# A change to a kernel

A Trainium2 kernel in raw Bass. Each change is traced through the code before it is run; then its result is given, and at the end why.

## The inputs

From the reference program:

~~~python
D_MODEL = 1024
BATCH = 1
SEQ = 2048
DEPTH = 1
DEC_BATCH = 1
DEC_SEQ = 1024
PAST_LEN = 128
MIX_WIDTH = D_MODEL
A_HEADS = 4
A_HEAD_DIM = MIX_WIDTH // 8
A_WIDTH = A_HEADS * A_HEAD_DIM
B_GROUPS = 4
B_GROUP_DIM = MIX_WIDTH // 8
B_WIDTH = B_GROUPS * B_GROUP_DIM
POOL_WINDOWS = (2, 4, 8, 16)
D_FF = ((8 * D_MODEL // 3 + 255) // 256) * 256
EPS = 1e-6
kernel_name = 'hybrid_fourier_pool_encoder'
_drawn_inputs = setup_inputs
def setup_inputs(seed: int = 0) -> dict:
    key = jax.random.key(seed)
    ks = jax.random.split(key, 16)
    f32 = jnp.float32
    def nrm(k, shape, fan_in):
        return jax.random.normal(k, shape, f32) * (fan_in ** -0.5)
    return {
        'x_prompt': jax.random.normal(ks[0], (BATCH, SEQ, D_MODEL), f32),
        'x_sample': jax.random.normal(ks[1], (DEC_BATCH, DEC_SEQ, D_MODEL), f32),
        'norm1_g': 1.0 + 0.02 * jax.random.normal(ks[2], (DEPTH, D_MODEL), f32),
        'w_in': nrm(ks[3], (DEPTH, D_MODEL, MIX_WIDTH), D_MODEL),
        'w_fourier': nrm(ks[4], (DEPTH, A_HEADS, A_HEAD_DIM, A_HEAD_DIM), A_HEAD_DIM),
        'w_pool': nrm(ks[5], (DEPTH, B_GROUPS, B_GROUP_DIM, B_GROUP_DIM), B_GROUP_DIM),
        'pool_scale': 1.0 + 0.02 * jax.random.normal(ks[6], (DEPTH, B_WIDTH), f32),
        'w_out': nrm(ks[7], (DEPTH, MIX_WIDTH, D_MODEL), MIX_WIDTH),
        'norm2_g': 1.0 + 0.02 * jax.random.normal(ks[8], (DEPTH, D_MODEL), f32),
        'w_gate': nrm(ks[9], (DEPTH, D_MODEL, D_FF), D_MODEL),
        'w_up': nrm(ks[10], (DEPTH, D_MODEL, D_FF), D_MODEL),
        'w_down': nrm(ks[11], (DEPTH, D_FF, D_MODEL), D_FF),
        'normf_g': 1.0 + 0.02 * jax.random.normal(ks[12], (D_MODEL,), f32),
    }
def setup_inputs(seed=0):
    import zlib
    import numpy as np
    out = dict(_drawn_inputs(seed))
    spreads = {}
    factors = {'norm1_g': 4.09, 'pool_scale': 5.19, 'norm2_g': 13.121, 'normf_g': 8.335}
    for name, (base, spread) in spreads.items():
        noise = np.random.default_rng([zlib.crc32(name.encode()), seed]).standard_normal(out[name].shape)
        drawn = base * np.exp(spread * noise) if base else spread * noise
        out[name] = __import__('jax').numpy.asarray(drawn.astype(out[name].dtype))
    for name, factor in factors.items():
        out[name] = (out[name] * factor).astype(out[name].dtype)
    return out
~~~

## The kernel

This version passes the check below. Parts that the changes do not touch are left out, as marked.

~~~python
from contextlib import ExitStack
import numpy as np
import concourse.bass as bass
from concourse import mybir
F32 = mybir.dt.float32
F32R = mybir.dt.float32r
ALU = mybir.AluOpType
ACT = mybir.ActivationFunctionType
P = 128
D = 1024
KT = D // P
SEQS = (2048, 1024)
TOKENS = sum(SEQS)
HALF = 512
EPS = 1e-6
HEADS = 4
# ... lines 17 to 21 left out
DMA = 16
# ... lines 23 to 38 left out
def fourier_tables():
    places, width = table_places()
    table = np.zeros((P, width))
    def put(key, rows_by_cols):
        rows, cols = rows_by_cols.shape
        for t in range(rows // P):
            table[:, places[key] + t * cols:places[key] + (t + 1) * cols] = rows_by_cols[t * P:(t + 1) * P]
# ... lines 46 to 55 left out
    channel = np.concatenate([np.cos(angle), np.sin(angle)], axis=1) / np.sqrt(P)
    return table.astype(np.float32), channel.astype(np.float32)
# ... lines 58 to 66 left out
    lo = ctx.enter_context(nc.sbuf_tensor(f"{name}_lo", shape, F32R))
    return lo, nc.alloc_sbuf_tensor_at(f"{name}_raw", shape, F32, offset=at)
class Ahead:
    def __init__(self, nc, ctx):
# ... lines 71 to 85 stand in the diff
        self.tab_loaded = sem("tab_loaded")
        self.z_loaded = sem("zh_loaded0")
        self.w_out_loaded = [sem(f"wout_loaded{i}") for i in range(KT)]
        self.y_loaded = sem("y_loaded")
        at = nc.sbuf_usable_end // 32 * 32
        self.end = at
        at -= 4 * 4 * D
        self.z_out = sb("z_out", [P, 4, HALF], F32, self.end - 4 * 4 * HALF)
        self.zy1 = sb("zy1", [P, HEADS * SEQS[1]], F32, at)
        self.x1 = sb("x1", [P, 4, D], F32, at)
# ... lines 96 to 98 left out
        at = self.end - 2 * 4 * 4 * D
        self.h_out = sb("h_out", [P, 4, KT, P], F32, at)
        self.acc = sb("acc", [P, 8, D], F32, at)
        self.z_stored = [sem(f"z_stored{i}") for i in range(4)]
        self.y_stored = [sem(f"y_stored{i}") for i in range(2)]
        self.yb_stored = [sem(f"yb_stored{i}") for i in range(4)]
        self.x1_stored = [sem(f"x1_stored{i}") for i in range(4)]
        self.h_stored = [sem(f"h_stored{i}") for i in range(4)]
        sizes = {"h": 4 * KT * HALF, "w": 4 * D, "gain": 4 * KT}
# ... lines 108 to 113 left out
        for i in range(3):
            at -= sizes["w"]
            self.w_raw.append(sb(f"w_raw{i}", [P, D], F32, at))
# ... lines 117 to 120 left out
    def reserve_top(self, ctx, stage, size):
        ctx.enter_context(self.nc.sbuf_tensor(f"ahead_top_{stage}", [P, size // 4], F32, side="right"))
        assert self.nc.sbuf_top <= self.end - size
    def reserve(self, ctx, stage, above_tables):
        at = -(-self.nc.sbuf_base // 32) * 32
        assert at == self.bottom
        ctx.enter_context(self.nc.sbuf_tensor(f"ahead_{stage}", [P, (self.tables_bytes + above_tables) // 4], F32))
def three_products(pe, out, w_hi, w_lo, m_hi, m_lo, first, last):
    pe.matmul(out, w_hi, m_hi, start=first, stop=False)
    pe.matmul(out, w_hi, m_lo, start=False, stop=False)
    return pe.matmul(out, w_lo, m_hi, start=False, stop=last)
def refined_rstd(dve, chain, done, std, var, tmp, rstd):
    dve.reciprocal(tmp, std).then_inc(chain, 1)
    dve.wait_ge(chain, done + 1)
    dve.scalar_tensor_tensor(out=rstd, in0=tmp, scalar=-0.5, in1=tmp, op0=ALU.mult, op1=ALU.mult).then_inc(chain, 1)
    dve.wait_ge(chain, done + 2)
    dve.tensor_tensor(rstd, rstd, var, ALU.mult).then_inc(chain, 1)
# ... lines 138 to 144 stand in the diff
        ahead.reserve_top(ctx, "project_in", 4 * 4 * HALF)
        def sb(name, shape, dt=F32):
            return ctx.enter_context(nc.sbuf_tensor(name, shape, dt))
        def sem(name):
            return ctx.enter_context(nc.semaphore(name))
        w_hi = sb("win_hi", [P, KT, D], F32R)
        w_lo, w_raw = low_over_raw(nc, ctx, "win", [P, KT, D])
        xin = sb("xin", [P, 2, 4, D])
# ... lines 153 to 159 stand in the diff
        var = sb("var1", [P, 2, 4])
        std = sb("std1", [P, 2, 4])
        tmp = sb("tmp1", [P, 2, 4])
        rstd = sb("rstd1", [P, 2, 4])
        z_ps = [ctx.enter_context(nc.psum_tensor(f"z_ps{i}", [P, HALF], F32)) for i in range(4)]
        t_ps = [ctx.enter_context(nc.psum_tensor(f"t_ps{i}", [P, HALF], F32)) for i in range(4)]
# ... lines 166 to 170 left out
        w_ready = sem("win_ready")
# ... lines 172 to 175 left out
        xn_ready = sem("xn_ready1")
# ... lines 177 to 180 left out
        z_staged = sem("z_staged")
        z_stored = ahead.z_stored
        block = ctx.enter_context(nc.Block())
        @block.sync
        def _(sp):
# ... lines 186 to 191 stand in the diff
            sp.dma_start(gain[:, :], g1).then_inc(const_loaded, DMA)
# ... lines 193 to 207 stand in the diff
                first = isinstance(j, int) and j == 0
                if not first:
                    act.wait_ge(x_loaded[slot], n * DMA)
                for t in range(4):
# ... lines 212 to 215 left out
                    act.activation(junk[:, :], xin[:, slot, t, :], ACT.Square,
# ... lines 217 to 223 left out
            def stage_z(j, c, first=False):
                act.wait_ge(z_ready, j * KT + c + 1)
                if not (first and c < 4):
                    act.wait_ge(z_stored[c % 4], (j * 2 + c // 4) * DMA)
                act.activation(z_out[:, c % 4, :], z_ps[c % 4][:, :], ACT.Copy).then_inc(z_staged, 1)
            def step(j, n_next, slot, first=False):
                squares(j + 1, n_next, 1 - slot)
                before = 5 if first else 3
                for c in range(before):
                    stage_z(j, c, first)
                for k in range(max(KT - before, 4)):
                    for d in range(2 * k, min(2 * k + 2, KT)):
                        round_h(j + 1, 1 - slot, d)
                    if before + k < KT:
                        stage_z(j, before + k, first)
            squares(0, 0, 0)
            for d in range(KT):
                act.wait_ge(w_loaded[d], DMA)
                act.activation(w_hi[:, d, :], w_raw[:, d, :], ACT.Copy).then_inc(w_hi_done, 1)
# ... lines 243 to 252 left out
        def _(dve):
            def norm(j, slot):
                dve.wait_ge(squares_done, j * 4 + 4)
                dve.tensor_scalar(var[:, slot, :], sumsq[:, slot, :], 1.0 / D, EPS, ALU.mult, ALU.add).then_inc(var_ready, 1)
                dve.wait_ge(std_ready, j + 1)
                refined_rstd(dve, rstd_chain, j * 4, std[:, slot, :], var[:, slot, :], tmp[:, slot, :], rstd[:, slot, :])
                for t in range(4):
                    dve.tensor_scalar(xin[:, slot, t, :], xin[:, slot, t, :], rstd[:, slot, t:t + 1], None,
                                      ALU.mult).then_inc(xn_ready, 1)
            def rest_of_h(j, slot, d):
                dve.wait_ge(h_hi_done, j * KT + d + 1)
                dve.scalar_tensor_tensor(out=h_lo[:, slot, d, :], in0=t_ps[d % 4][:, :], scalar=gain[:, d:d + 1],
                                         in1=h_hi[:, slot, d, :].bitcast(F32), op0=ALU.mult,
                                         op1=ALU.subtract).then_inc(h_ready, 1)
            def step(j, slot):
                norm(j + 1, 1 - slot)
                for d in range(KT):
                    rest_of_h(j + 1, 1 - slot, d)
            norm(0, 0)
            dve.wait_ge(const_loaded, 2 * DMA)
            for d in range(KT):
                dve.wait_ge(w_hi_done, d + 1)
                dve.tensor_tensor(w_lo[:, d, :], w_raw[:, d, :], w_hi[:, d, :].bitcast(F32),
                                  ALU.subtract).then_inc(w_ready, 1)
                rest_of_h(0, 0, d)
            step(0, 0)
            with dve.Fori(0, (NJ - 2) // 2) as it:
                step(it * 2 + 1, 1)
                step(it * 2 + 2, 0)
        @block.tensor
        def _(pe):
            def transposes(j, slot, d, first=False):
                if d == 0:
                    pe.wait_ge(xn_ready, j * 4 + 4)
                if not (first and d < 4):
                    pe.wait_ge(h_ready, j * KT + d - 3)
                for t in range(4):
                    mm = pe.transpose(t_ps[d % 4][:, t * P:(t + 1) * P], xin[:, slot, t, d * P:(d + 1) * P], eye[:, :])
                mm.then_inc(transposed, 1)
            def product(slot, c, d):
                return three_products(pe, z_ps[c % 4][:, :], w_hi[:, d, c * P:(c + 1) * P], w_lo[:, d, c * P:(c + 1) * P],
                                      h_hi[:, slot, d, :], h_lo[:, slot, d, :], d == 0, d == KT - 1)
            def products(j, slot, c):
                pe.wait_ge(z_staged, j * KT + c - 3)
                for d in range(KT):
                    if c == 0:
                        pe.wait_ge(h_ready, j * KT + d + 1)
                    mm = product(slot, c, d)
                mm.then_inc(z_ready, 1)
            def step(j, slot, begin=0):
                before = 4 if begin else 2
                for c in range(begin, max(KT, before + 4)):
                    if c < KT:
                        products(j, slot, c)
                    if 0 <= c - before < 4:
                        transposes(j + 1, 1 - slot, 2 * (c - before))
                        transposes(j + 1, 1 - slot, 2 * (c - before) + 1)
# ... lines 310 to 312 left out
            for d in range(KT):
# ... lines 314 to 316 left out
                pe.wait_ge(w_ready, d + 1)
                for c in range(4):
                    mm = product(0, c, d)
                    if d == KT - 1:
                        mm.then_inc(z_ready, 1)
            step(0, 0, begin=4)
            with pe.Fori(0, (NJ - 2) // 2) as it:
                step(it * 2 + 1, 1)
# ... lines 325 to 337 stand in the diff
    NCOL = 4
    def plan(S):
        lv = levels(S)
# ... lines 341 to 358 left out
        for i, (f, part) in enumerate(tiles):
            M = next((M for M in lv if fold_at[M, part] <= f < fold_at[M, part] + M // 4 // P), BASE)
# ... lines 361 to 374 left out
    ch0 = [0, HEADS * len(plans[0]["groups"])]
    fold0 = [0, HEADS * plans[0]["folds"]]
    chain0 = [0, HEADS * plans[0]["chain"]]
    stage0 = [CREDIT, CREDIT + HEADS * plans[0]["stages"]]
    tok0 = [0, SEQS[0]]
    chunk0 = [0, HEADS * SEQS[0] // HALF]
# ... lines 381 to 384 left out
    BEGIN = 2
    PER_HEAD = len(chunks) // (2 * HEADS - BEGIN)
    def chunks_of(q, h):
        n = (q * HEADS + h - BEGIN) * PER_HEAD
        return range(n, n + PER_HEAD) if n >= 0 else range(0)
    RAW = TW // 4
    with ExitStack() as ctx:
        def sb(name, shape, dt=F32):
            return ctx.enter_context(nc.sbuf_tensor(name, shape, dt))
        def sem(name):
            return ctx.enter_context(nc.semaphore(name))
        ahead.reserve(ctx, "mix", 4 * HEADS * SMAX)
        ahead.reserve_top(ctx, "mix", ahead.yb_bytes)
        tab_lo, tab_raw, tab_loaded = ahead.tab_lo, ahead.tab_raw, ahead.tab_loaded
        tab_hi = sb("tab_hi", [P, TW], F32R)
        zys = [ahead.zy, ahead.zy1]
        folds = sb("folds", [P, NF, P])
        scratch = sb("scratch", [P, SMAX - BASE + SMAX // 2 + 1])
        sums, diff = scratch[:, :SMAX - BASE], scratch[:, SMAX - BASE:]
# ... lines 404 to 411 stand in the diff
        edges = sb("edges", [P, sum(WINDOWS) + 4])
        zb = sb("zb", [P, 4, PAD + SMAX + PAD])
        win = [sb(f"win{i}", [P, PAD + SMAX + PAD]) for i in range(2)]
        yb = ahead.yb
        ch_ps = [ctx.enter_context(nc.psum_tensor(f"ch_ps{i}", [P, NCOL, P], F32)) for i in range(2)]
        cos_ps = [ctx.enter_context(nc.psum_tensor(f"cos_ps{i}", [P, SMAX // 4], F32)) for i in range(2)]
# ... lines 418 to 424 stand in the diff
        chan_w_ps_ready = sem("chan_w_ps_ready")
        chan_w_ready = sem("chan_w_ready")
        z_loaded = [ahead.z_loaded] + [sem(f"zh_loaded{i}") for i in range(1, 2 * HEADS)]
# ... lines 428 to 440 left out
        yb_ready = sem("yb_ready")
        yb_staged = sem("yb_staged")
        yb_stored = ahead.yb_stored
# ... lines 444 to 459 stand in the diff
            load_head(0, 2)
            load_head(0, 3)
            for g in (2, 0, 1):
                load_group(0, g)
            for s in range(4):
                sp.wait_ge(ahead.z_stored[s], 2 * TOKENS // HALF * DMA)
            for h in range(HEADS):
                load_head(1, h)
            for q, S in enumerate(SEQS):
                for h in range(HEADS):
                    for n in chunks_of(q, h):
                        of, g, c = chunks[n]
# ... lines 472 to 477 stand in the diff
                            for i in range(4):
                                sp.wait_ge(yb_stored[i], chunk0[1] // 4 * DMA)
                            sp.dma_start(ahead.y_raw[:, :, :], y_scr[:, :, 0:HALF].rearrange("c p s -> p c s")).then_inc(ahead.y_loaded, DMA)
                    sp.wait_ge(stage_done, (h + 1) * plans[q]["stages"] + stage0[q])
# ... lines 482 to 489 stand in the diff
            def chain(ins):
                nonlocal chained
                chained += 1
                ins.then_inc(pool_chain, 1)
                pool.wait_ge(pool_chain, chained)
            def group(q, g):
                S, k, e = SEQS[q], WINDOWS[g], edge_at[g]
                pool.wait_ge(zb_loaded[g], (q + 1) * DMA)
                if q or g != ORDER[0]:
                    pool.wait_ge(d_by_pool, 4 * q + ORDER.index(g))
                src, lo, hi = zb[:, g, :], PAD - k // 2 + 1, PAD + S + k // 2 - 1
                chain(pool.tensor_tensor(win[0][:, lo:hi], src[:, lo - 1:hi - 1], src[:, lo:hi], ALU.add))
                n, a = 2, 0
                while n < k:
                    lo, hi = lo + n // 2, hi - n // 2
                    chain(pool.tensor_tensor(win[1 - a][:, lo:hi], win[a][:, lo - n // 2:hi - n // 2],
                                             win[a][:, lo + n // 2:hi + n // 2], ALU.add))
                    n, a = 2 * n, 1 - a
                s = win[a][:, PAD:PAD + S]
                z = src[:, PAD:PAD + S]
                inverse = edges[:, inverse_at + g:inverse_at + g + 1].to_broadcast([P, S - k])
                pool.tensor_tensor(s[:, k // 2:S - k // 2], s[:, k // 2:S - k // 2], inverse, ALU.mult)
                pool.tensor_tensor(s[:, :k // 2], s[:, :k // 2], edges[:, e:e + k // 2], ALU.mult)
                chain(pool.tensor_tensor(s[:, S - k // 2:], s[:, S - k // 2:], edges[:, e + k // 2:e + k], ALU.mult))
                pool.tensor_tensor(z, s, z, ALU.subtract).then_inc(d_by_pool, 1)
            pool.memset(diff[:, SMAX // 2:], 0.0).then_inc(zeroed, 1)
            for g in range(4):
                pool.memset(zb[:, g, 0:PAD], 0.0).then_inc(zeroed, 1)
                pool.memset(zb[:, g, PAD + SEQS[0]:PAD + SEQS[0] + PAD], 0.0).then_inc(zeroed, 1)
            pool.wait_ge(zeroed, 9)
            pool.wait_ge(pool_w_loaded, 3 * DMA)
            for g in ORDER:
                group(0, g)
            for i, g in enumerate(ORDER):
                pool.wait_ge(yb_ready, (i + 1) * (SEQS[0] // HALF))
                pool.memset(zb[:, g, PAD + SEQS[1]:PAD + SEQS[1] + PAD], 0.0).then_inc(zeroed, 1)
                pool.wait_ge(zeroed, 9 + i + 1)
                group(1, g)
        @block.scalar
        def _(act):
            act.wait_ge(tab_loaded, DMA)
            for n in range(4):
                act.activation(tab_hi[:, n * RAW:(n + 1) * RAW], tab_raw[:, n * RAW:(n + 1) * RAW], ACT.Copy).then_inc(tab_hi_done, 1)
# ... lines 533 to 584 left out
        def _(dve):
# ... lines 586 to 639 left out
            def outputs(q, h, level):
                S, L, M = SEQS[q], len(plans[q]["levels"]), plans[q]["levels"][level]
                m, step = M // 4, S // M
                y = zys[q][:, bass.ds(h * S, S)]
                dve.wait_ge(sine_copied, h * L + (q * HEADS * len(plans[0]["levels"]) + level + 1))
# ... lines 645 to 685 left out
            for h in range(HEADS):
                dve.wait_ge(z_loaded[HEADS + h], DMA)
# ... lines 688 to 694 left out
        def _(pe):
            pe.wait_ge(chan_loaded, 2 * DMA)
            for part in range(2):
                for h in range(HEADS):
                    mm = pe.matmul(ch_ps[part][:, h, :], chan[:, part, :], wf[:, h, :], start=True, stop=True)
            mm.then_inc(chan_w_ps_ready, 1)
# ... lines 701 to 703 left out
            def channel_products(q, h, g, first=False):
# ... lines 705 to 711 left out
                for i, t in enumerate(p["groups"][g]):
                    f, part = p["tiles"][t]
                    mm = pe.matmul(ch_ps[g % 2][:, i, :], folds[:, f, :], chan_w_of(h, part), start=True, stop=True)
                mm.then_inc(ch_ready, 1)
            def transform(p, out, M, part, width, rows, first, last):
                for r in range(rows):
                    t = p["tile_at"][M, part] + r
                    a = places[M, part] + r * width
                    mm = three_products(pe, out, uv_hi[:, t, :], uv_lo[:, t, :], tab_hi[:, a:a + width], tab_lo[:, a:a + width],
                                        first and r == 0, last and r == rows - 1)
                return mm
            def level_products(q, h, level):
                p = plans[q]
                M = p["levels"][level]
# ... lines 726 to 779 left out
def project_out(nc, ahead, y_scr, x, ident, w_gate, w_up, g2, x1_scr, h2_scr):
    NT = TOKENS // P
    with ExitStack() as ctx:
        def sb(name, shape, dt=F32):
            return ctx.enter_context(nc.sbuf_tensor(name, shape, dt))
        def sem(name):
            return ctx.enter_context(nc.semaphore(name))
        ahead.reserve(ctx, "project_out", 4 * KT * D)
        ahead.reserve_top(ctx, "project_out", ahead.top_bytes)
        w_hi = sb("wout_hi", [P, KT, D], F32R)
        w_lo, w_raw, y_raw = ahead.w_out_lo, ahead.w_out_raw, ahead.y_raw
        y_hi = sb("y_hi", [P, 4, KT, P], F32R)
        y_lo = sb("y_lo", [P, 4, KT, P], F32R)
        x1, h_out = ahead.x1, ahead.h_out
        xn = sb("xn", [P, 2, D])
        junk = sb("junk3", [P, D])
# ... lines 796 to 801 left out
        o_ps = [ctx.enter_context(nc.psum_tensor(f"o_ps{i}", [P, HALF], F32)) for i in range(4)]
        t_ps = [ctx.enter_context(nc.psum_tensor(f"t3_ps{i}", [P, 4, P], F32)) for i in range(4)]
        const_loaded = sem("const_loaded3")
        w_loaded, y_loaded = ahead.w_out_loaded, ahead.y_loaded
        w_hi_done = sem("wout_hi_done")
        w_ready = sem("wout_ready")
        x_loaded = [sem(f"x3_loaded{i}") for i in range(4)]
        y_hi_done = sem("y_hi_done")
        y_ready = sem("y_ready")
        o_ready_half = sem("o_ready_half")
# ... lines 812 to 816 left out
        xn_ready = sem("xn_ready3")
        transposed = sem("transposed3")
        h_staged = sem("h_staged3")
        x1_stored, h_stored = ahead.x1_stored, ahead.h_stored
        block = ctx.enter_context(nc.Block())
        @block.sync
        def _(sp):
            def load_y(j):
# ... lines 825 to 848 stand in the diff
                act.wait_ge(y_loaded, (j + 1) * DMA)
                if not first:
                    act.wait_ge(o_ready_half, j * 8 + 2 * (t - 3))
                act.activation(y_hi[:, t, :, :], y_raw[:, :, t * P:(t + 1) * P], ACT.Copy).then_inc(y_hi_done, 1)
            def norm(n, t):
                act.wait_ge(x1_ready, n * 2 + 2)
                act.activation(junk[:, :], x1[:, t, :], ACT.Square, accum_out=sumsq[:, t:t + 1]).then_inc(squares_done, 1)
                act.wait_ge(var_ready, n + 1)
                act.activation(std[:, t:t + 1], var[:, t:t + 1], ACT.Sqrt).then_inc(std_ready, 1)
            def stage_h(m, slot, stored=None):
                for k in range(2):
                    act.wait_ge(transposed, m * 2 + (k + 1))
                    if k == 0 and stored is not None:
                        act.wait_ge(h_stored[slot], stored)
                    act.activation(h_out[:, slot, 4 * k:4 * k + 4, :], t_ps[(slot % 2) * 2 + k][:, :, :], ACT.Copy).then_inc(h_staged, 1)
            def step(j, t, lead=True, first=False):
                n = j * 4 + t
                if lead:
                    round_y(j + (t + 2) // 4, (t + 2) % 4, first=first and t < 2)
                if not (first and t == 0):
                    norm(n - 1, (t + 3) % 4)
                    uses = j if t else j - 1
                    stage_h(n - 1, (t + 3) % 4, None if isinstance(uses, int) and uses < 1 else uses * DMA)
            for d in range(KT):
# ... lines 873 to 875 left out
                act.activation(w_hi[:, d, :], w_raw[:, d, :], ACT.Copy).then_inc(w_hi_done, 1)
            round_y(0, 1, first=True)
            for s in range(4):
                act.wait_ge(ahead.yb_stored[s], HEADS * TOKENS // HALF // 4 * DMA)
# ... lines 880 to 891 left out
        def _(dve):
            def rest_of_y(j, t):
                dve.wait_ge(y_hi_done, j * 4 + (t + 1))
                dve.tensor_tensor(y_lo[:, t, :, :], y_raw[:, :, t * P:(t + 1) * P], y_hi[:, t, :, :].bitcast(F32),
                                  ALU.subtract).then_inc(y_ready, 1)
            def residual(m, slot, loads):
                dve.wait_ge(x_loaded[slot], loads)
                for c in range(2):
                    dve.wait_ge(o_ready_half, m * 2 + (c + 1))
                    dve.tensor_tensor(x1[:, slot, c * HALF:(c + 1) * HALF], o_ps[(slot % 2) * 2 + c][:, :],
                                      x1[:, slot, c * HALF:(c + 1) * HALF], ALU.add).then_inc(x1_ready, 1)
                dve.wait_ge(squares_done, m + 1)
                one = slice(slot, slot + 1)
                dve.tensor_scalar(var[:, one], sumsq[:, one], 1.0 / D, EPS, ALU.mult, ALU.add).then_inc(var_ready, 1)
                dve.wait_ge(std_ready, m + 1)
                refined_rstd(dve, rstd_chain, m * 4, std[:, one], var[:, one], tmp[:, one], rstd[:, one])
                dve.tensor_scalar(xn[:, slot % 2, :], x1[:, slot, :], rstd[:, one], None, ALU.mult).then_inc(xn_ready, 1)
            def step(j, t, lead=True, first=False):
                if lead:
                    rest_of_y(j + (t + 2) // 4, (t + 2) % 4)
                if not (first and t == 0):
                    residual(j * 4 + (t - 1), (t + 3) % 4, (j + 1) * DMA if t else j * DMA)
            rest_of_y(0, 0)
            for d in range(KT):
                dve.wait_ge(w_hi_done, d + 1)
                dve.tensor_tensor(w_lo[:, d, :], w_raw[:, d, :], w_hi[:, d, :].bitcast(F32),
                                  ALU.subtract).then_inc(w_ready, 1)
            rest_of_y(0, 1)
            for t in range(4):
                step(0, t, first=True)
            with dve.Fori(1, NT // 4 - 1) as j:
                for t in range(4):
                    step(j, t)
            for t in range(4):
                step(NT // 4 - 1, t, lead=t < 2)
# ... lines 927 to 943 stand in the diff
                for k in range(2):
                    if not first:
                        pe.wait_ge(h_staged, m * 2 + (k - 3))
                    for i in range(4):
                        d = 4 * k + i
                        mm = pe.transpose(t_ps[(slot % 2) * 2 + k][:, i, :], xn[:, slot % 2, d * P:(d + 1) * P], eye[:, :])
                    mm.then_inc(transposed, 1)
            def step(j, t, first=False):
                products(j * 4 + t, t, first)
                if not (first and t == 0):
                    transposes(j * 4 + (t - 1), (t + 3) % 4, first=first and t < 3)
            pe.wait_ge(const_loaded, DMA)
            for t in range(4):
                step(0, t, first=True)
            with pe.Fori(1, NT // 4) as j:
# ... lines 959 to 981 stand in the diff
    NP = FT // 2
    ST = HALF // P
    with ExitStack() as ctx:
        def sb(name, shape, dt=F32):
            return ctx.enter_context(nc.sbuf_tensor(name, shape, dt))
        def sem(name):
            return ctx.enter_context(nc.semaphore(name))
# ... lines 989 to 993 left out
        w_hi = sb("w_hi4", [P, 6, D], F32R)
        w_lo = sb("w_lo4", [P, 6, D], F32R)
# ... lines 996 to 999 left out
        junk = sb("junk4", [P, D])
        gain2 = ahead.gain2
        gain_f = sb("gain_f", [P, D])
# ... lines 1003 to 1009 left out
        down_ps = [ctx.enter_context(nc.psum_tensor(f"down_ps{i}", [P, HALF], F32)) for i in range(4)]
# ... lines 1011 to 1013 left out
        w_ready = sem("w_ready4")
# ... lines 1015 to 1032 left out
        block = ctx.enter_context(nc.Block())
# ... lines 1034 to 1047 left out
        def _(sp):
            def load_weights(q, i, ks):
                for k in ks:
                    sp.wait_ge(w_ready, q * 6 + (k - 2))
# ... lines 1052 to 1060 left out
            def load_h(b, half):
                if not fixed(b, 0):
                    sp.wait_ge(up_ready, b * (4 * NP) + (2 * half - 2))
                sp.dma_start(h_raw[half][:, :, :],
                             h2_scr[:, :, bass.ds(b * TB + half * HALF, HALF)].rearrange("d p s -> p d s")).then_inc(h_loaded[half], DMA)
            def load_x1(b, half):
                if not fixed(b, 0):
                    sp.wait_ge(out_stored[half], b * (ST * DMA))
                sp.dma_start(acc[:, half * ST:(half + 1) * ST, :],
                             x1_scr[bass.ds(b * TB + half * HALF, HALF), :].rearrange("(t p) n -> p t n", p=P)).then_inc(x1_loaded[half], DMA)
# ... lines 1071 to 1086 left out
            for t in range(4):
                sp.wait_ge(ahead.x1_stored[t], TOKENS // P // 4 * DMA)
                sp.wait_ge(ahead.h_stored[t], TOKENS // P // 4 * DMA)
            run(sp, body, lambda: None)
        @block.scalar
        def _(act):
            def round_w(q, ks):
                for k in ks:
# ... lines 1095 to 1101 left out
                    act.activation(w_hi[:, k % 6, :], raw[k % 3][:, :], ACT.Copy).then_inc(w_hi_done, 1)
# ... lines 1103 to 1160 left out
        def _(dve):
            def rest_of_w(q, ks):
                for k in ks:
                    dve.wait_ge(w_hi_done, q * 6 + (k + 1))
                    dve.tensor_tensor(w_lo[:, k % 6, :], raw[k % 3][:, :], w_hi[:, k % 6, :].bitcast(F32),
                                      ALU.subtract).then_inc(w_ready, 1)
# ... lines 1167 to 1172 left out
            def product(q, m):
                dve.wait_ge(silu_done, q * 4 + (m + 1))
                dve.wait_ge(up_ready, q * 4 + (m + 1))
                dve.tensor_tensor(prod[:, m % 2, :], up_ps[m % 2][:, :], silu[:, m % 2, :], ALU.mult).then_inc(prod_done, 1)
                dve.wait_ge(a_hi_done, q * 4 + (m + 1))
                dve.tensor_tensor(a_lo[:, m, :], prod[:, m % 2, :], a_hi[:, m, :].bitcast(F32),
                                  ALU.subtract).then_inc(a_ready, 1)
# ... lines 1180 to 1188 left out
            def last_norm_var(b, half):
# ... lines 1190 to 1192 left out
                dve.tensor_scalar(var[:, these], sumsq[:, these], 1.0 / D, EPS, ALU.mult, ALU.add).then_inc(var_ready, 1)
# ... lines 1194 to 1235 left out
        def _(pe):
            def up(q, m, b, first):
# ... lines 1238 to 1240 left out
                for part, ps in ((0, gate_ps), (1, up_ps)):
                    k = 2 * tile + part
                    if half == 0:
                        pe.wait_ge(w_ready, q * 6 + (k + 1))
                    for d in range(KT):
                        if first and tile == 0 and part == 0:
                            pe.wait_ge(h_ready, b * (2 * KT) + (half * KT + d + 1))
                        mm = three_products(pe, ps[m % 2][:, :], w_hi[:, k, d * P:(d + 1) * P], w_lo[:, k, d * P:(d + 1) * P],
                                            h_hi[:, half, d, :], h_lo[half][:, d, :], d == 0, d == KT - 1)
                    mm.then_inc((gate_ready, up_ready)[part], 1)
            def down(q, half):
                pe.wait_ge(a_ready, q * 4 + (2 * half + 2))
                if half == 0:
                    pe.wait_ge(w_ready, q * 6 + 6)
                for t in range(ST):
                    for c in range(2):
# ... lines 1257 to 1259 left out
                        for f in range(2):
                            m = 2 * half + f
                            mm = three_products(pe, down_ps[g % 4][:, :], a_hi[:, m, t * P:(t + 1) * P], a_lo[:, m, t * P:(t + 1) * P],
                                                w_hi[:, 4 + f, c * HALF:(c + 1) * HALF], w_lo[:, 4 + f, c * HALF:(c + 1) * HALF],
                                                f == 0, f == 1)
                        mm.then_inc(down_ready, 1)
# ... lines 1266 to 1275 left out
        @block.gpsimd
        def _(pool):
            def store(b, half):
                for t in range(ST):
                    pool.wait_ge(out_ready, b * (2 * ST) + (half * ST + t + 1))
                    pool.dma_start(out[bass.ds(b * TB + (half * ST + t) * P, P), :],
                                   acc[:, half * ST + t, :]).then_inc(out_stored[half], DMA)
            with pool.Fori(0, NB) as b:
                for half in range(2):
                    store(b, half)
            for half in range(2):
                pool.wait_ge(out_stored[half], NB * ST * DMA)
def encoder(nc, x, w_in, w_fourier, w_pool, w_out, w_gate, w_up, w_down, g1, g2, gf, pool_gain,
            table, channel, edge, ident, out):
    def scratch(name, shape):
        return nc.dram_tensor(name, shape, F32, kind="Internal").ap()
    z_scr = scratch("z_scr", (KT, P, TOKENS))
    y_scr = scratch("y_scr", (KT, P, TOKENS))
    x1_scr = scratch("x1_scr", (TOKENS, D))
# ... lines 1295 to 1302 stand in the diff
    import concourse.bacc as bacc
    from concourse.bass_utils import run_bass_kernel_spmd
    def a(v):
        return np.ascontiguousarray(np.asarray(v))
# ... lines 1307 to 1310 left out
    table, channel = fourier_tables()
    arrays = {
        "x": a(np.concatenate([a(x_prompt)[0], a(x_sample)[0]], axis=0)),
        "w_in": a(w_in)[0],
        "w_fourier": a(w_fourier)[0],
        "w_pool": a(w_pool)[0],
        "w_out": a(w_out)[0],
# ... lines 1318 to 1320 left out
        "g1": by_partition(a(norm1_g)[0]),
        "g2": by_partition(a(norm2_g)[0]),
        "gf": a(normf_g),
        "pool_gain": by_partition(a(pool_scale)[0]),
        "table": table,
        "channel": channel,
        "edge": edge_counts(),
        "ident": np.eye(P, dtype=np.float32),
# ... lines 1329 to 1332 left out
    out = nc.dram_tensor("out", (TOKENS, D), F32, kind="ExternalOutput").ap()
# ... lines 1334 to 1337 left out
~~~

## The check

Each version is built for the chip and then run in the instruction-level simulator with its race detector on. The run must end, and the outputs must be finite and agree with the reference within bounds. A version can fail by a data race, a semaphore race, a deadlock, NaN or inf, wrong values, a read of memory that it has not written, or a refusal by the build. The simulator fills memory that was never written with NaN and refuses most reads of bytes that still belong to an earlier tile.

## Change 1, to the kernel above

~~~diff
--- before.py
+++ after.py
@@ -71,15 +71,19 @@
         self.nc = nc
         self.bottom = -(-nc.sbuf_base // 32) * 32
         TW = table_places()[1]
-        above = self.bottom + 4 * TW
+        tables = self.bottom + 4 * (2 + HEADS) * P
+        above = tables + 4 * TW
+        self.tables_bytes = above - self.bottom
         def sb(name, shape, dt, offset):
             return nc.alloc_sbuf_tensor_at(name, shape, dt, offset=offset)
         def sem(name):
             return ctx.enter_context(nc.semaphore(name))
-        self.tables_bytes = 4 * TW
-        self.tab_lo = sb("tab_lo", [P, TW], F32R, self.bottom)
-        self.tab_raw = sb("tab_raw", [P, TW], F32, self.bottom)
-        self.y_raw = sb("y_raw", [P, KT, HALF], F32, self.bottom)
+        self.chan = sb("chan", [P, 2, P], F32, self.bottom)
+        self.wf = sb("wf", [P, HEADS, P], F32, self.bottom + 4 * 2 * P)
+        self.chan_loaded = sem("chan_loaded")
+        self.tab_lo = sb("tab_lo", [P, TW], F32R, tables)
+        self.tab_raw = sb("tab_raw", [P, TW], F32, tables)
+        self.y_raw = sb("y_raw", [P, KT, HALF], F32, tables)
         self.zy = sb("zy", [P, HEADS * SEQS[0]], F32, above)
         self.w_out_lo = sb("wout_lo", [P, KT, D], F32R, above)
         self.w_out_raw = sb("wout_raw", [P, KT, D], F32, above)
@@ -138,7 +142,7 @@
     dve.wait_ge(chain, done + 3)
     dve.scalar_tensor_tensor(out=rstd, in0=rstd, scalar=1.5, in1=tmp, op0=ALU.add, op1=ALU.mult).then_inc(chain, 1)
     dve.wait_ge(chain, done + 4)
-def project_in(nc, ahead, x, w_in, g1, ident, z_scr, table):
+def project_in(nc, ahead, x, w_in, g1, ident, z_scr, table, channel, w_fourier):
     NJ = TOKENS // HALF
     with ExitStack() as ctx:
         ahead.reserve(ctx, "project_in", 4 * SEQS[0])
@@ -153,7 +157,7 @@
         h_hi = sb("h_hi", [P, 2, KT, HALF], F32R)
         h_lo = sb("h_lo", [P, 2, KT, HALF], F32R)
         z_out = ahead.z_out
-        junk = sb("junk1", [P, D])
+        junk = sb("junk1", [P, D], mybir.dt.bfloat16)
         eye = sb("eye1", [P, P])
         gain = sb("gain1", [P, KT])
         sumsq = sb("sumsq1", [P, 2, 4])
@@ -186,6 +190,9 @@
             def load_x(j, slot):
                 sp.dma_start(xin[:, slot, :, :],
                              x[bass.ds(j * HALF, HALF), :].rearrange("(t p) d -> p t d", p=P)).then_inc(x_loaded[slot], DMA)
+            def store_z(j, c):
+                sp.wait_ge(z_staged, j * KT + c + 1)
+                sp.dma_start(z_scr[c, :, bass.ds(j * HALF, HALF)], z_out[:, c % 4, :]).then_inc(z_stored[c % 4], DMA)
             for t in range(4):
                 sp.dma_start(xin[:, 0, t, :], x[t * P:(t + 1) * P, :]).then_inc(x_first[t], DMA)
             sp.dma_start(eye[:, :], ident).then_inc(const_loaded, DMA)
@@ -193,15 +200,21 @@
             for d in range(KT):
                 sp.dma_start(w_raw[:, d, :], w_in[d * P:(d + 1) * P, :]).then_inc(w_loaded[d], DMA)
             load_x(1, 1)
-            with sp.Fori(0, (NJ - 2) // 2) as it:
+            with sp.Fori(0, NJ // 2 - 1) as it:
                 for slot in range(2):
-                    j = it * 2 + 2 + slot
-                    sp.wait_ge(transposed, (j - 1) * KT)
-                    load_x(j, slot)
+                    sp.wait_ge(transposed, (it * 2 + slot + 1) * KT)
+                    load_x(it * 2 + slot + 2, slot)
+                    for c in range(KT):
+                        store_z(it * 2 + slot, c)
+            sp.dma_start(ahead.chan[:, :, :], channel.rearrange("p (a c) -> p a c", a=2)).then_inc(ahead.chan_loaded, DMA)
+            sp.dma_start(ahead.wf[:, :, :], w_fourier.rearrange("h c d -> c h d")).then_inc(ahead.chan_loaded, DMA)
             sp.dma_start(ahead.tab_raw[:, :], table).then_inc(ahead.tab_loaded, DMA)
             for s in range(4):
                 sp.wait_ge(z_stored[s], 2 * (SEQS[0] // HALF) * DMA)
             sp.dma_start(ahead.zy[:, 0:SEQS[0]], z_scr[0, :, 0:SEQS[0]]).then_inc(ahead.z_loaded, DMA)
+            for j in range(NJ - 2, NJ):
+                for c in range(KT):
+                    store_z(j, c)
         @block.scalar
         def _(act):
             def squares(j, n, slot):
@@ -325,13 +338,7 @@
                 step(it * 2 + 2, 0)
             for c in range(KT):
                 products(NJ - 1, (NJ - 1) % 2, c)
-        @block.gpsimd
-        def _(pool):
-            with pool.Fori(0, NJ) as j:
-                for c in range(KT):
-                    pool.wait_ge(z_staged, j * KT + c + 1)
-                    pool.dma_start(z_scr[c, :, bass.ds(j * HALF, HALF)], z_out[:, c % 4, :]).then_inc(z_stored[c % 4], DMA)
-def mix(nc, ahead, w_out, z_scr, y_scr, channel, w_fourier, w_pool, pool_gain, edge):
+def mix(nc, ahead, w_out, z_scr, y_scr, w_pool, pool_gain, edge):
     places, TW = table_places()
     top = levels(max(SEQS))
     SMAX = max(SEQS)
@@ -404,8 +411,7 @@
         uv_hi = sb("uv_hi", [P, UV, P], F32R)
         uv_lo = sb("uv_lo", [P, UV, P], F32R)
         sine_part = sb("sine_part", [P, 2, SMAX // 4])
-        chan = sb("chan", [P, 2, P])
-        wf = sb("wf", [P, HEADS, P])
+        chan, wf, chan_loaded = ahead.chan, ahead.wf, ahead.chan_loaded
         chan_w = sb("chan_w", [P, 2, HEADS, P])
         wp = sb("wp", [P, 4, P])
         pg = sb("pg", [P, 4])
@@ -418,7 +424,6 @@
         sin_ps = [ctx.enter_context(nc.psum_tensor(f"sin_ps{i}", [P, SMAX // 4], F32)) for i in range(2)]
         base_ps = [sin_ps[len(p["levels"]) % 2][:, 0:BASE] for p in plans]
         yb_ps = [ctx.enter_context(nc.psum_tensor(f"yb_ps{i}", [P, HALF], F32)) for i in range(2)]
-        chan_loaded = sem("chan_loaded")
         pool_w_loaded = sem("pool_w_loaded")
         tab_hi_done = sem("tab_hi_done")
         tab_ready = sem("tab_ready")
@@ -444,16 +449,14 @@
         block = ctx.enter_context(nc.Block())
         @block.sync
         def _(sp):
-            sp.dma_start(chan[:, :, :], channel.rearrange("p (a c) -> p a c", a=2)).then_inc(chan_loaded, DMA)
-            sp.dma_start(wf[:, :, :], w_fourier.rearrange("h c d -> c h d")).then_inc(chan_loaded, DMA)
             def load_head(q, h):
                 S = SEQS[q]
                 sp.dma_start(zys[q][:, h * S:(h + 1) * S], z_scr[h, :, tok0[q]:tok0[q] + S]).then_inc(z_loaded[q * HEADS + h], DMA)
             def load_group(q, g):
                 S = SEQS[q]
                 sp.dma_start(zb[:, g, PAD:PAD + S], z_scr[HEADS + g, :, tok0[q]:tok0[q] + S]).then_inc(zb_loaded[g], DMA)
+            load_group(0, 3)
             load_head(0, 1)
-            load_group(0, 3)
             sp.dma_start(wp[:, :, :], w_pool.rearrange("g c d -> c g d")).then_inc(pool_w_loaded, DMA)
             sp.dma_start(pg[:, :], pool_gain).then_inc(pool_w_loaded, DMA)
             sp.dma_start(edges[:, :], edge).then_inc(pool_w_loaded, DMA)
@@ -472,6 +475,9 @@
                         at = tok0[of] + c * HALF
                         sp.wait_ge(yb_staged, n + 1)
                         sp.dma_start(y_scr[HEADS + g, :, at:at + HALF], yb[:, n % 4, :]).then_inc(yb_stored[n % 4], DMA)
+                        d = n - (HEADS - BEGIN) * PER_HEAD
+                        if 0 <= d < KT:
+                            sp.dma_start(ahead.w_out_raw[:, d, :], w_out[d * P:(d + 1) * P, :]).then_inc(ahead.w_out_loaded[d], DMA)
                         if of == 0 and c == SEQS[0] // HALF - 1:
                             load_group(1, g)
                         if n == chunk0[1] - 1:
@@ -482,8 +488,6 @@
                     sp.dma_start(y_scr[h, :, tok0[q]:tok0[q] + S], zys[q][:, h * S:(h + 1) * S]).then_inc(y_stored[q], DMA)
                 if q == 0:
                     sp.wait_ge(y_stored[0], HEADS * DMA)
-                    for d in range(KT):
-                        sp.dma_start(ahead.w_out_raw[:, d, :], w_out[d * P:(d + 1) * P, :]).then_inc(ahead.w_out_loaded[d], DMA)
         @block.gpsimd
         def _(pool):
             chained = 0
@@ -825,24 +829,45 @@
                 sp.dma_start(y_raw[:, :, :], y_scr[:, :, bass.ds(j * HALF, HALF)].rearrange("c p s -> p c s")).then_inc(y_loaded, DMA)
             def load_x(j, t):
                 sp.dma_start(x1[:, t, :], x[bass.ds(j * HALF + t * P, P), :]).then_inc(x_loaded[t], DMA)
+            def store_x1(j, t):
+                sp.wait_ge(xn_ready, j * 4 + (t + 1))
+                sp.dma_start(x1_scr[bass.ds(j * HALF + t * P, P), :], x1[:, t, :]).then_inc(x1_stored[t], DMA)
+            def store_h(m, slot):
+                sp.wait_ge(h_staged, m * 2 + 2)
+                sp.dma_start(h2_scr[:, :, bass.ds(m * P, P)].rearrange("d p s -> p d s"), h_out[:, slot, :, :]).then_inc(h_stored[slot], DMA)
             sp.dma_start(eye[:, :], ident).then_inc(const_loaded, DMA)
             sp.wait_ge(ahead.y_stored[1], HEADS * DMA)
             for t in range(4):
                 load_x(0, t)
             for s in range(4):
                 sp.wait_ge(ahead.yb_stored[s], HEADS * TOKENS // HALF // 4 * DMA)
-            with sp.Fori(1, NT // 4) as j:
-                sp.wait_ge(y_ready, j * 4)
-                load_y(j)
+            def step(j, t, more):
+                store_x1(j, t)
+                if t or not (isinstance(j, int) and j == 0):
+                    store_h(j * 4 + (t - 1), (t + 3) % 4)
+                if more and t == 1:
+                    sp.wait_ge(y_ready, (j + 1) * 4)
+                    load_y(j + 1)
+                if more and t:
+                    sp.wait_ge(x1_stored[t - 1], (j + 1) * DMA)
+                    load_x(j + 1, t - 1)
+                if more and t == 3:
+                    sp.wait_ge(x1_stored[3], (j + 1) * DMA)
+                    load_x(j + 1, 3)
+            for t in range(4):
+                step(0, t, True)
+            with sp.Fori(1, NT // 4 - 1) as j:
                 for t in range(4):
-                    sp.wait_ge(x1_stored[t], j * DMA)
-                    load_x(j, t)
+                    step(j, t, True)
             sp.dma_start(ahead.gain2[:, :], g2).then_inc(ahead.gain2_loaded, DMA)
             for i, w in enumerate((w_gate, w_up, w_gate)):
                 sp.dma_start(ahead.w_raw[i][:, :], w[i // 2]).then_inc(ahead.w_loaded[i], DMA)
             for t in range(4):
                 sp.wait_ge(h_stored[t], DMA)
             sp.dma_start(ahead.h2_raw[:, :, :], h2_scr[:, :, 0:HALF].rearrange("d p s -> p d s")).then_inc(ahead.h2_loaded, DMA)
+            for t in range(4):
+                step(NT // 4 - 1, t, False)
+            store_h(NT - 1, 3)
         @block.scalar
         def _(act):
             def round_y(j, t, first=False):
@@ -927,17 +952,25 @@
             residual(NT - 1, 3, NT // 4 * DMA)
         @block.tensor
         def _(pe):
+            def product(t, c, d):
+                return three_products(pe, o_ps[(t % 2) * 2 + c][:, :], y_hi[:, t, d, :], y_lo[:, t, d, :],
+                                      w_hi[:, d, c * HALF:(c + 1) * HALF], w_lo[:, d, c * HALF:(c + 1) * HALF],
+                                      d == 0, d == KT - 1)
             def products(n, t, first=False):
                 pe.wait_ge(y_ready, n + 1)
+                if first and t == 0:
+                    for d in range(KT):
+                        pe.wait_ge(w_ready, d + 1)
+                        for c in range(2):
+                            mm = product(t, c, d)
+                            if d == KT - 1:
+                                mm.then_inc(o_ready_half, 1)
+                    return
                 for c in range(2):
                     if not (first and t < 2):
                         pe.wait_ge(x1_ready, n * 2 + (c - 3))
                     for d in range(KT):
-                        if first and t == 0 and c == 0:
-                            pe.wait_ge(w_ready, d + 1)
-                        mm = three_products(pe, o_ps[(t % 2) * 2 + c][:, :], y_hi[:, t, d, :], y_lo[:, t, d, :],
-                                            w_hi[:, d, c * HALF:(c + 1) * HALF], w_lo[:, d, c * HALF:(c + 1) * HALF],
-                                            d == 0, d == KT - 1)
+                        mm = product(t, c, d)
                     mm.then_inc(o_ready_half, 1)
             def transposes(m, slot, first=False):
                 pe.wait_ge(xn_ready, m + 1)
@@ -959,23 +992,6 @@
                 for t in range(4):
                     step(j, t)
             transposes(NT - 1, 3)
-        @block.gpsimd
-        def _(pool):
-            def store_x1(j, t):
-                pool.wait_ge(xn_ready, j * 4 + (t + 1))
-                pool.dma_start(x1_scr[bass.ds(j * HALF + t * P, P), :], x1[:, t, :]).then_inc(x1_stored[t], DMA)
-            def store_h(m, slot):
-                pool.wait_ge(h_staged, m * 2 + 2)
-                pool.dma_start(h2_scr[:, :, bass.ds(m * P, P)].rearrange("d p s -> p d s"), h_out[:, slot, :, :]).then_inc(h_stored[slot], DMA)
-            for t in range(4):
-                store_x1(0, t)
-                if t:
-                    store_h(t - 1, t - 1)
-            with pool.Fori(1, NT // 4) as j:
-                for t in range(4):
-                    store_x1(j, t)
-                    store_h(j * 4 + (t - 1), (t + 3) % 4)
-            store_h(NT - 1, 3)
 def ffn(nc, ahead, x1_scr, h2_scr, w_gate, w_up, w_down, gf, out):
     TB = 2 * HALF
     NB = TOKENS // TB
@@ -1295,8 +1311,8 @@
     h2_scr = scratch("h2_scr", (KT, P, TOKENS))
     with ExitStack() as ctx:
         ahead = Ahead(nc, ctx)
-        project_in(nc, ahead, x, w_in, g1, ident, z_scr, table)
-        mix(nc, ahead, w_out, z_scr, y_scr, channel, w_fourier, w_pool, pool_gain, edge)
+        project_in(nc, ahead, x, w_in, g1, ident, z_scr, table, channel, w_fourier)
+        mix(nc, ahead, w_out, z_scr, y_scr, w_pool, pool_gain, edge)
         project_out(nc, ahead, y_scr, x, ident, w_gate, w_up, g2, x1_scr, h2_scr)
         ffn(nc, ahead, x1_scr, h2_scr, w_gate, w_up, w_down, gf, out)
 def kernel(x_prompt, x_sample, norm1_g, w_in, w_fourier, w_pool, pool_scale, w_out, norm2_g, w_gate, w_up, w_down, normf_g):
~~~

### Trace

**Step 1. The hunks in order.**
- `Ahead`: adds `chan` (1024 B) and `wf` (2048 B) at `self.bottom`, and `chan_loaded`. `tab_lo`, `tab_raw`, `y_raw` and everything placed at `above` move up by 3072 B. `tables_bytes` now covers both parts.
- `project_in`: `junk` becomes bf16. SP takes over the z stores and the loads of `chan` and `wf`. The gpsimd block goes.
- `mix`: `chan`, `wf` and `chan_loaded` come from `ahead`. `load_group(0, 3)` goes ahead of `load_head(0, 1)`. The eight `w_out_raw` loads move into the chunk loop.
- `project_out`: SP takes over `store_x1` and `store_h`, interleaved with `load_y` and `load_x`. PE's first tile runs `d` outermost over two banks. The gpsimd block goes.
- `encoder`: new argument lists.

**Step 2. Space and the junk dtype.** `project_in` gains 3072 B and loses 2048 B from `junk`, a net growth of 1024 B. `TW` comes from lines left out, so the total cannot be formed. In `mix` the same 3072 B only change owner. `junk` receives an ACT Square. Its sum goes to `sumsq`, declared by `sb` with the F32 default, and the Trainium skill's page "ScalarE activation tables" says the accumulator adds fp32 results. Nothing printed in `project_in` reads `junk`. The operand is legal in SBUF.

**Step 3. Can the z stores block the x loads in `project_in`?** NJ = 6, so the Fori has 2 trips.
- Trip 0, slot 0: `transposed` >= 8, load x(2), store z(0, 0..7).
- Trip 0, slot 1: `transposed` >= 16, load x(3), store z(1, ..).
- Trip 1: waits of 24 and 32, loads x(4) and x(5), stores z(2) and z(3).

`store_z(0, 7)` needs `z_staged` 8. ACT's step(0) needs x(1), already loaded, and `stage_z(0, 4)` needs `z_stored[0]` >= 16, given by `store_z(0, 0)`. For wait 24, PE's step(1) runs `transposes(2)` on x(2), which is issued before the z(0) stores. Blocks 4 and 5 have their x before the loop ends. No cycle appears.

After the loop each `z_stored[s]` has 4 * 2 * 16 = 128, which equals `2 * (SEQS[0] // HALF) * DMA`. SP has issued no later store by then, so the count is unambiguous. The head-0 load reads columns 0:2048, while z(4) and z(5) write from 2048 on. The last stores bring each semaphore to 192, the value `mix` waits for.

**Step 4. `chan` and `wf`.** Both are written by SP into the reserved bottom region under one semaphore, total 32. PE's `pe.wait_ge(chan_loaded, 2 * DMA)` takes the full count before the first matmul. That use is ordered.

**Step 5. `w_out_raw` over `zy`.** There are 16 + 8 = 24 chunks, so `PER_HEAD` = 24 // 6 = 4. The base is (4 - 2) * 4 = 8, so d = 0..7 falls on n = 8..15, in q = 1, h = 0 and 1. Each semaphore gets exactly one load. The region is `zy`, 32768 B. Its stores are complete because `sp.wait_ge(y_stored[0], HEADS * DMA)` still stands at the end of q = 0, before any n >= 8. `y_raw` keeps its place relative to the tables and its issue at n = 15. The two reordered early loads have separate semaphores and their z columns were already waited for.

**Step 6. PE's first tile in `project_out`.** For t = 0 it uses `o_ps[0]` and `o_ps[1]`, separate tensors of one 2 KiB bank each. Every group starts at d = 0 and stops at d = 7. The groups interleave across banks, so neither start clears the other's bits. `o_ready_half` gets 2 increments, c = 0 first, as `residual(0)` expects.

**Step 7. SP's new order in `project_out`.** Before the steps, SP loads the identity and x(0, 0..3). `y_loaded` stands at 16 from the load in `mix`. Then:
- step(0, 0): `store_x1(0, 0)` waits for `xn_ready` >= 1.
- step(0, 1): `store_x1(0, 1)` waits for `xn_ready` >= 2, then `store_h(0, 0)` waits for `h_staged` >= 2, then comes `y_ready` >= 4 and only then `load_y(1)`.

Question: can `xn_ready` reach 2 without `load_y(1)`?

**Step 8. DVE by hand.** After the weights and `rest_of_y(0, 1)`:
- step(0, 0): `rest_of_y(0, 2)`, no residual.
- step(0, 1): `rest_of_y(0, 3)`, then `residual(0, 0)`, so `y_ready` = 4 and `xn_ready` = 1.
- step(0, 2): `rest_of_y(j + (t + 2) // 4, (t + 2) % 4)` is `rest_of_y(1, 0)`, which waits for `y_hi_done` >= 5. `residual(1, 1)`, which would raise `xn_ready` to 2, comes after it on the same queue.

`y_hi_done` 5 needs ACT's `round_y(1, 0)`, called in ACT's step(0, 2). It first executes `act.wait_ge(y_loaded, (j + 1) * DMA)` with j = 1, so 32. The only source of the second 16 is SP's `load_y(1)`, queued behind `store_x1(0, 1)`.

The cycle is therefore: SP waits for `xn_ready` 2, DVE for `y_hi_done` 5, ACT for `y_loaded` 32, and that increment waits for SP. No timing avoids it, since each engine takes its waits in program order. In the old code gpsimd held the `xn_ready` wait, while SP needed only `y_ready` 4 before `load_y(1)`, so the two did not meet.

**Step 9. Could a line left out break the cycle?** The SP part is fully printed in the diff, and so are `rest_of_y`, `residual`, DVE's steps and the wait inside `round_y`. ACT lines 880 to 891 follow `round_y(0, 1, first=True)`, and the loads the old SP issued for j = 1..5 already cover every `load_y`. Nothing printed supplies another increment of `y_loaded`.

**Step 10. The remaining places.** `load_x(j + 1, t - 1)` waits for `x1_stored[t - 1]` >= (j + 1) * 16, so slot reuse is guarded. The early `h2_raw` load waits for each `h_stored[t]` >= 16, by then long met. The last steps bring each store count to 6 * 16 = 96, which `ffn` expects. None of these is reached.

**Step 11. Weighing.** The unformed `project_in` total is a small risk of a refusal, with only 1024 B of growth. The cycle in `project_out` at SP's step(0, 1) is certain on every schedule, and no race or wrong value precedes it in the traced stages. The forecast is a hang in `project_out`, with `project_in` and `mix` completing.

Verdict before the run: it deadlocks (chance of passing: 3 in 100).

### Result

The version deadlocked.

~~~text
DeadlockException: Deadlock detected!
simulate(): machine quiescent with 22 timeline(s) still parked — deadlock:
  Core 0: DVE waits for ACT, ACT waits for SP, SP waits for DVE.
  The program has branches, so an instruction said to be still to come may never run.
  Core 0: DVE is stuck at I-3945 (TensorTensor, kernel.py:920): y_hi_done (Sem198) is 4 and must be >= 5. ACT I-3670 (Activation, kernel.py
~~~

## Trying a fix

Step 8 found this cycle. The message's DVE stop, `y_hi_done` 4 against 5, is its `rest_of_y(1, 0)`; the ACT line is cut. `load_y(j + 1)` must precede `store_x1(j, 1)`, since `y_ready` reaches its count before that store's `xn_ready` count.

~~~diff
--- before.py
+++ after.py
@@ -843,10 +843,10 @@
                 sp.wait_ge(ahead.yb_stored[s], HEADS * TOKENS // HALF // 4 * DMA)
             def step(j, t, more):
+                if more and t == 1:
+                    sp.wait_ge(y_ready, (j + 1) * 4)
+                    load_y(j + 1)
                 store_x1(j, t)
                 if t or not (isinstance(j, int) and j == 0):
                     store_h(j * 4 + (t - 1), (t + 3) % 4)
-                if more and t == 1:
-                    sp.wait_ge(y_ready, (j + 1) * 4)
-                    load_y(j + 1)
                 if more and t:
                     sp.wait_ge(x1_stored[t - 1], (j + 1) * DMA)
~~~

`y_ready` 4(j + 1) comes from `rest_of_y(j, 3)`, before `residual(j * 4, 0)`, so it needs no later store or load from SP. The same order holds in every trip, and each `load_x` still follows its own store. The wait that guards `y_raw` is unchanged, as are all counts and the space. What remains is the risk of a fault in `ffn` or late in `project_out`, which the hang hid; the printed waits show none. Chance of passing: 91 in 100.

The patched version passed the check.

The run confirms that with `load_y(j + 1)` first the hang is gone and no second fault shows; the patched version was not run on a chip. The patch cures the fault. `store_x1(j, 0)` has already waited for an `xn_ready` count that DVE raises after `rest_of_y(j, 3)`, so the moved `y_ready` wait is met on arrival. It gives up only the place of two stores ahead of that load. The other hunks were not tested alone.

## Why change 1 failed

The deciding rule, from the code and the message, is that a wait blocks everything behind it on its engine, so a load must not stand behind a wait that can be met only after another engine has passed a wait for that load. Here `residual(1, 1)` reads nothing that `load_y(1)` brings; it needs that load because `rest_of_y(1, 0)` stands ahead of it on DVE's queue, and `round_y(1, 0)` ahead of `norm(1, 1)` on ACT's. Before the change the store waits stood on gpsimd, and SP reached `load_y(1)` on `y_ready` alone. A chip would hang too: the Trainium skill's page "Debugging Trainium Hangs" names unsatisfiable waits as a cause (not run).

The trace in hindsight. The forecast was right, and by the real cause. Step 8 decided it by running DVE's `step(0, 1)` and `step(0, 2)` by hand; step 7 supplied SP's side of the ring.

Step 2 could not form the space total because `TW` is left out; the failing version built and ran, which settles that doubt. Step 5's 24 chunks rest on a left-out list, though 4 groups times 3072 / 512 gives the same count. The clean close of steps 3 to 6 and 10 is supported by the patched version, which passes with those waits and counts unchanged. The trace named no second fault, and the run showed none.

To carry over. When stores are moved from their own queue onto the one that issues loads, list the waits now standing before each load, and check by hand in the first trips whether any of them needs work that follows a consumer of that same load.
